# A change to a kernel

A Trainium2 kernel in raw Bass. Each change is traced through the code before it is run; then its result is given, and at the end why.

## The inputs

From the reference program:

~~~python
D_MODEL = 1024
BATCH = 1
SEQ = 512
DEPTH = 1
CHUNK = 64
Q_BLOCK = 128
EPS = 1e-6
NEG_INF = -1e30
MLA_HEADS = 8
MLA_Q_RANK = 384
MLA_KV_RANK = 256
MLA_NOPE_DIM = 64
MLA_ROPE_DIM = 32
MLA_V_DIM = 64
ROPE_BASE = 10000.0
SWA_Q_HEADS = 16
SWA_KV_HEADS = 2
SWA_GROUP = SWA_Q_HEADS // SWA_KV_HEADS
SWA_HEAD_DIM = 64
SWA_WINDOW = 128
SWA_WINDOW_CHUNKS = SWA_WINDOW // CHUNK
REL_BUCKETS = 32
REL_MAX_DIST = 128
D_FF = 2816
N_BRANCHES = 2
IN_SIZES = (MLA_Q_RANK, MLA_KV_RANK, MLA_ROPE_DIM,
            SWA_Q_HEADS * SWA_HEAD_DIM, SWA_KV_HEADS * SWA_HEAD_DIM, SWA_KV_HEADS * SWA_HEAD_DIM)
D_IN = sum(IN_SIZES)
IN_SPLIT_POINTS = tuple(int(s) for s in np.cumsum(IN_SIZES)[:-1])
MLA_OUT = MLA_HEADS * MLA_V_DIM
SWA_OUT = SWA_Q_HEADS * SWA_HEAD_DIM
kernel_name = "chunk_causal_hybrid_mla_swa_block"
_drawn_inputs = setup_inputs
def setup_inputs(seed: int = 0) -> dict:
    key = jax.random.key(seed)
    ks = jax.random.split(key, 24)
    def dense(k, fan_in, fan_out):
        return jax.random.normal(k, (DEPTH, fan_in, fan_out), jnp.float32) * fan_in ** -0.5
    def gain(k, dim):
        return 1.0 + 0.01 * jax.random.normal(k, (DEPTH, dim), jnp.float32)
    return {
        "x": jax.random.normal(ks[0], (BATCH, SEQ, D_MODEL), jnp.float32),
        "ffn1_norm": gain(ks[1], D_MODEL),
        "ffn1_w1": dense(ks[2], D_MODEL, D_FF),
        "ffn1_w3": dense(ks[3], D_MODEL, D_FF),
        "ffn1_w2": dense(ks[4], D_FF, D_MODEL),
        "mix_norm": gain(ks[5], D_MODEL),
        "w_in": dense(ks[6], D_MODEL, D_IN),
        "mla_q_norm": gain(ks[7], MLA_Q_RANK),
        "mla_w_uq": dense(ks[8], MLA_Q_RANK, MLA_HEADS * (MLA_NOPE_DIM + MLA_ROPE_DIM)),
        "mla_kv_norm": gain(ks[9], MLA_KV_RANK),
        "mla_w_ukv": dense(ks[10], MLA_KV_RANK, MLA_HEADS * (MLA_NOPE_DIM + MLA_V_DIM)),
        "rel_table": 0.5 * jax.random.normal(ks[11], (REL_BUCKETS, SWA_Q_HEADS), jnp.float32),
        "swa_sinks": 0.5 * jax.random.normal(ks[12], (DEPTH, SWA_Q_HEADS), jnp.float32),
        "w_gate": dense(ks[13], D_MODEL, N_BRANCHES * D_MODEL),
        "w_o_mla": dense(ks[14], MLA_OUT, D_MODEL),
        "w_o_swa": dense(ks[15], SWA_OUT, D_MODEL),
        "w_out": dense(ks[16], D_MODEL, D_MODEL),
        "ffn2_norm": gain(ks[17], D_MODEL),
        "ffn2_w1": dense(ks[18], D_MODEL, D_FF),
        "ffn2_w3": dense(ks[19], D_MODEL, D_FF),
        "ffn2_w2": dense(ks[20], D_FF, D_MODEL),
        "final_norm": 1.0 + 0.01 * jax.random.normal(ks[21], (D_MODEL,), jnp.float32),
    }
def setup_inputs(seed=0):
    import zlib
    import numpy as np
    out = dict(_drawn_inputs(seed))
    spreads = {}
    factors = {'ffn1_norm': 8.0,
     'mix_norm': 8.0,
     'mla_q_norm': 22.916,
     'mla_kv_norm': 25.453,
     'swa_sinks': 8.0,
     'ffn2_norm': 47.033,
     'final_norm': 30.078,
     'rel_table': 3.924}
    for name, (base, spread) in spreads.items():
        noise = np.random.default_rng([zlib.crc32(name.encode()), seed]).standard_normal(out[name].shape)
        drawn = base * np.exp(spread * noise) if base else spread * noise
        out[name] = __import__('jax').numpy.asarray(drawn.astype(out[name].dtype))
    for name, factor in factors.items():
        out[name] = (out[name] * factor).astype(out[name].dtype)
    return out
~~~

## The kernel

This version passes the check below. Parts that the changes do not touch are left out, as marked.

~~~python
import concourse.bass as bass
from concourse import mybir
from contextlib import ExitStack
import numpy as np
D, S, FF = 1024, 512, 2816
P = 128
KD = D // P
EPS = 1e-6
CHUNK = 64
NC = S // CHUNK
TT = S // P
NEG = -1e30
QR, KVR, ROPE, NOPE, VD = 384, 256, 32, 64, 64
MH = 8
SH, SKV, SD = 16, 2, 64
SG = SH // SKV
BUCKETS, MAX_DIST = 32, 128
BAND = 2 * CHUNK
NDIST = BAND + CHUNK - 1
PARTS = (8, 8, 6)
UNIT = 8 * P
STAGED, SPLIT = 4, 2
U_KS, U_VS, U_QS, U_LAT, U_KPE, U_UK, U_UV, U_UQ, U_GATE, U_OA, U_OB, U_OUT, U_MIX = (
    0, 1, 2, 10, 15, 16, 17, 18, 21, 37, 41, 49, 57)
G_QS, G_LAT, G_SUM, G_SPREAD, G_KPE, G_UK, G_UV, G_UQ, G_GATE, G_OA, G_OB, G_OUT, G_MIX = (
# ... lines 26 to 29 left out
UNITS = FFN2_U + FFN_UNITS
W_STEPS, M_STEPS = NC * 2, MH * TT
STEPS = W_STEPS + M_STEPS
def fillers():
    def halves(kind, t):
        return [(kind, t, 0), (kind, t, 1)]
    pieces = (halves("latent", 0) + halves("latent", 1) + halves("latent", 2) + [("sum", 0, "kv")]
# ... lines 37 to 39 left out
                 ("spread", 0, "q"), ("uv", 0, 0), ("round", 0, "q"), ("uv", 1, 0), ("rest", 0, "q"), ("uv", 2, 0),
                 ("uv", 3, 0), ("uq", 0, 0)])
    later = [("uq", h, 0) for h in range(1, MH)]
# ... lines 43 to 50 stand in the diff
            while at < len(todo) and (spent + cost[todo[at][0]] / 2) * steps < total * (n + 1):
                spent += cost[todo[at][0]]
                plan[-1].append(todo[at])
# ... lines 54 to 77 left out
def trunk_layer(nc, x_t, gains, ffn1_w1, ffn1_w3, ffn1_w2, ffn2_w1, ffn2_w3, ffn2_w2, w_in, w_kpe, w_uk,
# ... lines 79 to 82 left out
    bias_rows = nc.dram_tensor("bias_rows", [SH, CHUNK, NDIST], f32)
    with ExitStack() as ctx:
        def sb(name, shape, dt=f32, scope=ctx):
            return scope.enter_context(nc.sbuf_tensor(name, shape, dt))
        def sem(name):
            return ctx.enter_context(nc.semaphore(name))
# ... lines 89 to 94 left out
        rms = sb("rms", [P, S])
        acc = sb("acc", [P, 2, S])
        sq = sb("sq", [P, 2, S])
        diag = sb("diag", [P, TT, P])
        var, rstd, corr, minus_half = (sb(n, [P, TT]) for n in ("var", "rstd", "corr", "minus_half"))
        gain = sb("gain", [P, 4 * KD + 5, 1])
        idn = sb("idn", [P, P])
        one = sb("one", [P, P])
        rope_sb = sb("rope_sb", [P, S])
        mask_sb = sb("mask_sb", [P, P])
        bias = sb("bias", [P, SG // 2, SKV, BAND])
        sink = sb("sink", [P, 2, 4])
# ... lines 107 to 113 left out
            hot = sb("hot", [BUCKETS, NDIST], f32, ffn)
            rel = sb("rel", [BUCKETS, SH], f32, ffn)
            rel_rows = sb("rel_rows", [SH, NDIST], f32, ffn)
# ... lines 117 to 129 left out
        qs = sb("qs", [P, SG // 2, NC, 2, CHUNK], f32, mix)
        ks = sb("ks", [P, SKV, CHUNK + S], f32, mix)
        vband = sb("vband", [P, NC, P], f32, mix)
# ... lines 133 to 135 left out
        vs_t = probs[:, :, :].rearrange("p a b -> p (a b)")[:, 0:CHUNK + S]
        gsum = probs
        bank = [ctx.enter_context(nc.psum_tensor(f"bank{b}", [P, S], f32)) for b in range(8)]
        O_BANK, S_BANK, T_BANK, RMS_BANK, SUM_BANK = 2, 4, 6, 6, 7
        def filler_bank(r):
            return bank[(3, 0, 1)[(r - G_LAT[0]) % 3]]
        staged_in = [sem(f"staged_in{n}") for n in range(STAGED)]
# ... lines 143 to 150 stand in the diff
        rstd_step, diag_ready = sem("rstd_step"), sem("diag_ready")
        rms_banked, rms_ready = sem("rms_banked"), sem("rms_ready")
        tanh_done, silu_step, h_hi_done, h_ready = sem("tanh_done"), sem("silu_step"), sem("h_hi_done"), sem("h_ready")
        rel_banked, rel_copied, rows_out, bias_in = sem("rel_banked"), sem("rel_copied"), sem("rows_out"), sem("bias_in")
        lat_hi_done, lat_ready = sem("lat_hi_done"), sem("lat_ready")
        kpe_step, kpe_ready, ks_clear = sem("kpe_step"), sem("kpe_ready"), sem("ks_clear")
        vband_banked, vband_ready = sem("vband_banked"), sem("vband_ready")
        q_nope, q_ready = sem("q_nope"), sem("q_ready")
        s_ready, s_step, max_ready, exp_done = sem("s_ready"), sem("s_step"), sem("max_ready"), sem("exp_done")
        den_step, swa_rden = sem("den_step"), sem("swa_rden")
        swa_probs, mla_probs = sem("swa_probs"), sem("mla_probs")
        t_ready, t_read, pv_done, o_read = sem("t_ready"), sem("t_read"), sem("pv_done"), sem("o_read")
        swa_hi_done, swa_ready = sem("swa_hi_done"), sem("swa_ready")
# ... lines 164 to 170 stand in the diff
        norm_width = (D, D, KVR, QR, D, D)
        summed_at = {NORM_X1: (ss_ready, 1), NORM_MIX: (ss_ready, 2), NORM_KV: (grp_ready, MIX_G + G_SUM["kv"] + 1),
                     NORM_Q: (grp_ready, MIX_G + G_SUM["q"] + 1), NORM_X2: (ss_ready, 3), NORM_OUT: (ss_ready, 4)}
# ... lines 174 to 179 stand in the diff
            for i in range(first):
                body(i)
            if n - last - first == 1:
                body(first)
            elif n - last > first:
                with eng.Fori(first, n - last) as i:
                    body(i)
            for i in range(n - last, n):
                body(i)
# ... lines 189 to 191 left out
        def norm_rows(t):
            return slice(t * P, (t + 1) * P)
# ... lines 194 to 201 left out
        def _(sp):
            def load(src, u, i=0):
                wait_past(sp, lo_done, u - STAGED + 1 + 4 * i)
                cols = int(np.prod(src.shape[1:]))
                sp.dma_start(staged[:, u % STAGED, 0:cols], src).then_inc(staged_in[u % STAGED], 16)
            def ffn_loads(ub, w1, w3, w2):
                f0 = 0
                for nf in PARTS:
                    def up(i):
                        for j in range(2):
# ... lines 212 to 220 stand in the diff
                        for j in range(4):
                            load(w2[4 * i + j, :, f0 * P:(f0 + nf) * P], ub + j, i)
# ... lines 223 to 228 stand in the diff
                for pair in range(SG // 2):
                    src = bass.AP(bias_rows, (2 * pair + half) * CHUNK * NDIST + CHUNK - 1,
                                  [[NDIST - 1, CHUNK], [SG * CHUNK * NDIST, SKV], [1, BAND]])
                    sp.dma_start(bias[half * CHUNK:(half + 1) * CHUNK, pair], src).then_inc(bias_in, 16)
# ... lines 233 to 247 left out
                load(w_uq[t], u + U_UQ + t)
            loop(sp, 4, tiles_of(w_gate, U_GATE))
            loop(sp, 1, tiles_of(w_oa, U_OA))
# ... lines 251 to 267 stand in the diff
                pool.memset(acc[:, n % 2, :], 0.0).then_inc(acc_clear, 1)
            def add_square(n, t, i=0):
                s = sq_base[n] + t
                pool.wait_ge(acc_clear, n + 1)
                pool.wait_ge(sq_done, s + 1 + 4 * i)
                wait_past(pool, acc_done, s + 4 * i)
                pool.tensor_tensor(acc[:, n % 2, :], acc[:, n % 2, :], sq[:, s % 2, :], ALU.add)\
                    .then_inc(acc_done, 1)
# ... lines 276 to 282 left out
            def ffn_program(fb, n, of, bring=None):
                root(of)
                for p, nf in enumerate(PARTS):
                    def hidden_lo(i):
                        for j in range(2):
                            pool.wait_ge(h_hi_done, fb + j + 1 + 2 * i)
                            pool.tensor_tensor(h_lo[:, 2 * i + j, :], hid[:, (fb + j) % 2, :],
                                               h_hi[:, 2 * i + j, :].bitcast(f32), ALU.subtract)\
                                .then_inc(h_ready, 1)
                    loop(pool, nf // 2, hidden_lo)
                    fb += nf
# ... lines 294 to 300 stand in the diff
                pool.dma_start(bias_rows.ap(), src).then_inc(rows_out, 16)
            pool.memset(minus_half[:, :], -0.5).then_inc(half_ready, 1)
            clear_acc(NORM_X1)
# ... lines 304 to 306 left out
            pool.wait_ge(grp_ready, MIX_G)
            pool.memset(ks[:, :, :], 0.0).then_inc(ks_clear, 1)
# ... lines 309 to 315 left out
            def normalise(n):
                alone(swa_probs, n + 1)
                pool.wait_ge(swa_rden, n + 1)
                tiles = probs[:, n % 2, :].rearrange("p (t k) -> p t k", t=4)
                pool.tensor_tensor(tiles, tiles, rden[:, n % 2, :].unsqueeze(2).to_broadcast([P, 4, P]), ALU.mult)\
                    .then_inc(swa_probs, 1)
# ... lines 322 to 349 left out
            def summed_lo(i):
                for j in range(4):
                    pool.wait_ge(sum_hi_done, j + 1 + 4 * i)
                    pool.tensor_tensor(summed[:, 4 * i + j, 1, :], gsum[:, j % 2, :],
                                       summed[:, 4 * i + j, 0, :].bitcast(f32), ALU.subtract).then_inc(sum_ready, 1)
            loop(pool, 2, summed_lo)
            clear_acc(NORM_X2)
# ... lines 357 to 362 stand in the diff
            act.dma_start(hot[:, :], onehot).then_inc(rel_in, 16)
            act.dma_start(rel[:, :], rel_table).then_inc(rel_in, 16)
            def split_hi(u, i=0):
                if isinstance(i, int) and u + 4 * i >= UNITS:
                    return
                act.wait_ge(staged_in[u % STAGED], 16 * (u // STAGED + 1) + 16 * i)
                if u >= SPLIT:
                    act.wait_ge(grp_ready, groups_by(u - SPLIT) + 4 * i)
                else:
                    wait_past(act, grp_ready, u - SPLIT + 1 + 4 * i)
                nc.scalar.activation(w_hi[:, u % SPLIT, :], staged[:, u % STAGED, :], ACT.Copy).then_inc(hi_done, 1)
            def square(n, src, t, i=0):
                s = sq_base[n] + t
                nc.scalar.activation(sq[:, s % 2, :], src, ACT.Square).then_inc(sq_done, 1)
            def square_free(n, t, i=0):
                wait_past(act, acc_done, sq_base[n] + t - 1 + 4 * i)
            def scale_hi(layer, t, i=0):
                k = 4 * i + t
                nc.scalar.activation(xg_hi[:, k, :], x[:, k, :], ACT.Copy,
                                     scale=gain[:, layer * KD + k, :]).then_inc(xg_hi_done, 1)
# ... lines 383 to 389 left out
            def down_tiles(u, g, n, layer, i, final=False):
                for j in range(4):
                    split_hi(u + j + SPLIT, i)
                    if n is None:
                        continue
                    square_free(n, j, i)
                    act.wait_ge(grp_read, g + j + 1 + 4 * i)
# ... lines 397 to 402 stand in the diff
                        up_tile(u, g, fb, 0, i)
                        up_tile(u + 2, g + 2, fb + 1, 1, i)
                    if p == 0:
                        split_hi(u + SPLIT)
                        split_hi(u + 1 + SPLIT)
                        act.wait_ge(grp_read, g + 1)
                        nc.scalar.activation(silu[:, 0, :], a_rms[:, 0, :], ACT.Tanh, scale=0.5).then_inc(tanh_done, 1)
# ... lines 410 to 415 left out
                        loop(act, nf // 2, up)
                    u, g, fb = u + 2 * nf, g + 2 * nf, fb + nf
                    end = p == len(PARTS) - 1
# ... lines 419 to 442 stand in the diff
                if n >= 2:
                    act.wait_ge(t_ready, n - 1)
                if n < W_STEPS:
                    nc.scalar.activation(sinkd[:, n % 2, :], sinkd[:, n % 2, :], ACT.Exp)
                    for t in range(4):
                        e = nc.scalar.activation(probs[:, n % 2, t * P:(t + 1) * P], b[:, t * P:(t + 1) * P], ACT.Exp,
                                                 bias=nmax[:, n % 2, t:t + 1], accum_out=den[:, n % 2, t:t + 1])
                    e.then_inc(exp_done, 1)
                else:
                    keys = query_keys(m_step(n)[1])
                    nc.scalar.activation(probs[:, n % 2, 0:keys], b[:, 0:keys], ACT.Exp, bias=nmax[:, n % 2, 0:1],
                                         scale=M_SCALE, accum_out=den[:, n % 2, 0:1]).then_inc(exp_done, 1)
# ... lines 455 to 479 left out
            def filler(kind, t, part):
# ... lines 481 to 507 left out
                            split_hi(u + w + SPLIT)
                elif kind == "gate" and part == 1:
                    split_hi(u + U_GATE + t + SPLIT)
# ... lines 511 to 517 stand in the diff
            for n in range(STEPS):
                if n >= 1:
# ... lines 520 to 537 left out
            def ob_tiles(i):
                for j in range(4):
                    split_hi(u + U_OB + j + SPLIT, i)
                    act.wait_ge(sum_made, j + 1 + 4 * i)
                    nc.scalar.activation(summed[:, 4 * i + j, 0, :], gsum[:, j % 2, :], ACT.Copy)\
                        .then_inc(sum_hi_done, 1)
# ... lines 544 to 549 stand in the diff
                if isinstance(i, int) and u + 4 * i >= UNITS:
                    return
                dve.wait_ge(hi_done, u + 1 + 4 * i)
                nc.vector.tensor_tensor(w_lo[:, u % SPLIT, :], staged[:, u % STAGED, :],
                                        w_hi[:, u % SPLIT, :].bitcast(f32), ALU.subtract).then_inc(lo_done, 1)
# ... lines 555 to 561 left out
            def variance(n, b, signal):
                dve.wait_ge(*summed_at[n])
                nc.vector.tensor_scalar(var[:, :], b[:, 0:TT], 1.0 / norm_width[n], EPS, ALU.mult, ALU.add)\
                    .then_inc(signal, 1)
            def rstd_columns(n):
                step = 3 * n
                def done(ins):
                    nonlocal step
                    ins.then_inc(rstd_step, 1)
# ... lines 571 to 576 stand in the diff
                done(nc.vector.scalar_tensor_tensor(out=rstd[:, :], in0=corr[:, :], scalar=1.5, in1=rstd[:, :],
                                                    op0=ALU.add, op1=ALU.mult))
                nc.vector.tensor_tensor(diag[:, :, :], idn[:, :].unsqueeze(1).to_broadcast([P, TT, P]),
                                        rstd[:, :].unsqueeze(2).to_broadcast([P, TT, P]), ALU.mult)\
                    .then_inc(diag_ready, 1)
            def read_rms(n):
                dve.wait_ge(rms_banked, spread_at[n])
                nc.vector.tensor_copy(rms[:, :], bank[RMS_BANK][:, :]).then_inc(rms_ready, 1)
                dve.wait_ge(rms_ready, spread_at[n])
# ... lines 586 to 593 left out
            def read_b(g, f, j, i):
                dve.wait_ge(grp_ready, g + 1 + 4 * i)
                dve.wait_ge(silu_step, 2 * f + 2 + 4 * i)
                wait_past(dve, h_ready, f - 1 + 2 * i)
                nc.vector.tensor_tensor(hid[:, j, :], bank[g % 4][:, :], silu[:, j, :], ALU.mult).then_inc(grp_read, 1)
            def up_tile(u, g, f, j, i):
                split_lo(u + SPLIT, i)
                read_a(g, f, j, i)
                split_lo(u + 1 + SPLIT, i)
                read_b(g + 1, f, j, i)
# ... lines 604 to 622 stand in the diff
                        read_rms(n)
                        read_a(g, fb, 0, 0)
                        read_b(g + 1, fb, 0, 0)
                        up_tile(u + 2, g + 2, fb + 1, 1, 0)
                        with dve.Fori(1, nf // 2) as i:
                            up(i)
                    else:
                        loop(dve, nf // 2, up)
                    u, g, fb = u + 2 * nf, g + 2 * nf, fb + nf
                    end = p == len(PARTS) - 1
                    loop(dve, 2, lambda i: down_tiles(u, g, 0.25, layer if end else None, i),
                         last=1 if u + KD == UNITS else 0)
                    u, g = u + KD, g + KD
            split_lo(0)
# ... lines 637 to 676 stand in the diff
                def done(ins):
                    ins.then_inc(s_step, 1)
                    steps[0] += 1
                    dve.wait_ge(s_step, steps[0])
# ... lines 681 to 683 left out
                if n < W_STEPS:
                    c, half = n // 2, n % 2
# ... lines 686 to 703 left out
            def normalise(n):
                def done(ins):
                    ins.then_inc(den_step, 1)
                    dsteps[0] += 1
                    dve.wait_ge(den_step, dsteps[0])
                dve.wait_ge(exp_done, n + 1)
                if n < W_STEPS:
                    if n >= 2:
                        dve.wait_ge(swa_probs, n - 1)
                    done(nc.vector.tensor_tensor(den[:, n % 2, :], den[:, n % 2, :], sinkd[:, n % 2, :], ALU.add))
                    nc.vector.reciprocal(rden[:, n % 2, :], den[:, n % 2, :]).then_inc(swa_rden, 1)
                else:
                    keys = query_keys(m_step(n)[1])
                    if n < W_STEPS + 2:
                        dve.wait_ge(swa_probs, n - 1)
                    done(nc.vector.reciprocal(rden[:, n % 2, 0:1], den[:, n % 2, 0:1]))
                    nc.vector.tensor_scalar(probs[:, n % 2, 0:keys], probs[:, n % 2, 0:keys], rden[:, n % 2, 0:1],
                                            None, ALU.mult).then_inc(mla_probs, 1)
# ... lines 722 to 726 left out
            def filler(kind, t, part):
# ... lines 728 to 793 left out
                elif kind == "gate" and part == 1:
                    gg = g + G_GATE + t
                    dve.wait_ge(grp_ready, gg + 1)
                    nc.vector.tensor_tensor(gates[:, t // 2, t % 2, :], filler_bank(G_GATE + t)[:, :], rms[:, :],
# ... lines 798 to 807 stand in the diff
                if n + 2 < STEPS:
                    scores(n + 2)
# ... lines 810 to 827 left out
            def ob_tiles(i):
                for j in range(4):
# ... lines 830 to 833 left out
                    nc.vector.scalar_tensor_tensor(out=gates[:, k, 1, :], in0=gates[:, k, 1, :], scalar=1.0,
                                                   in1=bank[(g + G_OB + j) % 4][:, :], op0=ALU.add, op1=ALU.mult)\
                        .then_inc(grp_read, 1)
                    dve.wait_ge(grp_read, g + G_OB + j + 1 + 4 * i)
                    wait_past(dve, sum_ready, j - 1 + 4 * i)
                    nc.vector.tensor_tensor(gsum[:, j % 2, :], gates[:, k, 0, :], gates[:, k, 1, :], ALU.add)\
                        .then_inc(sum_made, 1)
            loop(dve, 2, ob_tiles, first=1)
            loop(dve, 2, lambda i: down_tiles(u + U_OUT, g + G_OUT, 0.5, 2, i))
            ffn_program(FFN2_U, FFN2_G, sum(PARTS), None, NORM_X2)
# ... lines 844 to 853 stand in the diff
                wh, wl = w_hi[:, u % SPLIT, w_cols], w_lo[:, u % SPLIT, w_cols]
                nc.tensor.matmul(o, wh, hi, start=start, stop=False)
                nc.tensor.matmul(o, wh, lo, start=False, stop=False)
                return nc.tensor.matmul(o, wl, hi, start=False, stop=stop)
            def unit_ready(u, i=0):
                pe.wait_ge(lo_done, u + 1 + 4 * i)
            def bank_free(g, i=0):
                wait_past(pe, grp_read, g - 3 + 4 * i)
                return bank[g % 4]
            def product(u, g, src, nk, i=0, arrive=None):
                unit_ready(u, i)
                o = bank_free(g, i)[:, :]
                for k in range(nk):
                    if arrive:
# ... lines 868 to 900 stand in the diff
                    else:
# ... lines 902 to 916 stand in the diff
                if n < 2:
                    pe.wait_ge(vband_ready, 2)
                    pe.wait_ge(grp_read, g + G_QS + 4 * (n + 1))
                else:
                    pe.wait_ge(exp_done, n - 1)
                if n < W_STEPS:
                    c, half = n // 2, n % 2
                    for j in range(2):
                        pair = 2 * half + j
                        last = nc.tensor.matmul(b[:, j * 2 * BAND:(j + 1) * 2 * BAND],
                                                qs[:, pair, c, :, :].rearrange("p a b -> p (a b)"),
                                                ks[:, :, c * CHUNK:c * CHUNK + BAND], start=True, stop=True)
                    last.then_inc(s_ready, 1)
                else:
                    h, i = m_step(n)
                    if i == 0:
                        pe.wait_ge(q_ready, h + 1)
                        pe.wait_ge(kpe_ready, MH)
# ... lines 935 to 945 stand in the diff
                    pe.wait_ge(rel_copied, 1)
                    for c in range(NC):
                        last = nc.tensor.transpose(bank[S_BANK + c // 4][:, (c % 4) * P:(c % 4 + 1) * P],
                                                   vs_t[:, c * CHUNK:c * CHUNK + BAND], idn[:, :])
# ... lines 950 to 956 stand in the diff
                    pe.wait_ge(swa_probs, n + 1)
                else:
                    pe.wait_ge(mla_probs, n - W_STEPS + 1)
                if n >= 2:
                    pe.wait_ge(t_read, n - 1)
                for t in range(4 if n < W_STEPS else m_step(n)[1] + 1):
                    to = (t % 2) * 2 + t // 2 if n < W_STEPS else t
                    last = nc.tensor.transpose(b[:, to * P:(to + 1) * P], probs[:, n % 2, t * P:(t + 1) * P], idn[:, :])
                last.then_inc(t_ready, 1)
            def swa_values(n):
                half = n % 2
# ... lines 968 to 1004 left out
            def filler(kind, t, part):
# ... lines 1006 to 1023 left out
                elif kind == "uv":
# ... lines 1025 to 1027 left out
                    for k in range(2):
# ... lines 1029 to 1032 left out
                        last = nc.tensor.matmul(o, cl, vh, start=False, stop=k == 1)
                    last.then_inc(grp_ready, 1)
                elif kind == "uq":
                    o = next_bank(G_UQ + t)[:, :]
                    pe.wait_ge(lat_ready, 5)
                    for k in range(3):
                        tile = 3 * t + k
                        unit_ready(u + U_UQ + tile // 8)
# ... lines 1041 to 1047 stand in the diff
                    scores(n + 2)
                transposes(n)
                for piece in PLAN[n + 1]:
# ... lines 1051 to 1058 left out
            for d in range(KD):
# ... lines 1060 to 1064 left out
                for k in range(4):
                    tile = d % 2 * 4 + k
                    last = three(o, slice(tile * P, (tile + 1) * P), uu, om[:, 0, k, :], om[:, 1, k, :], k == 0, k == 3)
                last.then_inc(grp_ready, 1)
            pe.wait_ge(swa_ready, KD)
            def ob_tiles(i):
                for j in range(4):
                    product(u + U_OB + j, g + G_OB + j, from_x, KD, i)
# ... lines 1073 to 1081 stand in the diff
            sum_squares(NORM_OUT)
            spread_rms(NORM_OUT)
def buckets():
    half = BUCKETS // 2
# ... lines 1086 to 1096 left out
    rope = np.concatenate([cos, cos, -sin, sin] * 2).astype(np.float32)
    mask = np.zeros((P, P), np.float32)
    mask[:CHUNK, CHUNK:] = NEG
    return dict(ident=np.eye(P, dtype=np.float32), ones=np.ones((P, P), np.float32), onehot=onehot, rope=rope, mask=mask)
# ... lines 1101 to 1128 left out
    sinks = np.repeat(a["swa_sinks"][0][head], CHUNK, axis=0)
# ... lines 1130 to 1133 left out
    out.update(w_in=tiles(big), w_kpe=kpe.reshape(KD, P, 2 * ROPE).transpose(1, 0, 2).reshape(P, -1),
               w_uk=uk.transpose(1, 0, 2).reshape(P, -1), w_uv=uv.reshape(P, -1), w_uq=uq.reshape(3, P, UNIT),
               w_gate=gate.reshape(16, P, D), w_oa=oa.reshape(4, P, UNIT), w_ob=tiles(ob), w_out=tiles(a["w_out"][0]),
               rel_table=a["rel_table"], sinks=sinks)
# ... lines 1138 to 1153 left out
~~~

## The check

Each version is built for the chip and then run in the instruction-level simulator with its race detector on. The run must end, and the outputs must be finite and agree with the reference within bounds. A version can fail by a data race, a semaphore race, a deadlock, NaN or inf, wrong values, a read of memory that it has not written, or a refusal by the build. The simulator fills memory that was never written with NaN and refuses most reads of bytes that still belong to an earlier tile. The race detector takes semaphore waits and drains, with what follows from them, as order. Queue order serves between TensorE's matmuls and transposes, except in the row-tile case below; on another engine it does not order a compute instruction's write after an earlier compute instruction's read, whatever the distance. It also counts as data races, when nothing orders them, two engines on one PSUM bank and 32-partition quadrant, reads included; two matmuls from different row tiles of one tiling mode into one bank and quadrant; and two Pool instructions in which different Q7 cores both read or both write the same 16 partitions, the cores being counted from each operand's start partition. A wait on an engine's compute instruction covers its earlier compute instructions. Most reads of SBUF or PSUM bytes last written under another tensor's name are refused, padding included.

## Change 1, to the kernel above

~~~diff
--- before.py
+++ after.py
@@ -43,8 +43,8 @@
     for t in range(2 * KD - 1):
         later += halves("gate", t)
     cost = dict(latent=12, kpe=12, sum=2, root=0, spread=4, round=0, rest=0, uk=6, uv=6, uq=9, gate=12)
-    plan = []
-    for todo, steps in ((pieces, W_STEPS - 2), (later, STEPS - W_STEPS + 3)):
+    plan = [pieces[:2]]
+    for todo, steps in ((pieces[2:], W_STEPS - 3), (later, STEPS - W_STEPS + 3)):
         total, spent, at = sum(cost[p[0]] for p in todo), 0, 0
         for n in range(steps):
             plan.append([])
@@ -143,8 +143,8 @@
         hi_done, lo_done = sem("hi_done"), sem("lo_done")
         grp_ready = sem("grp_ready")
         grp_read = sem("grp_read")
-        x_in = [sem(f"x_in{n}") for n in range(KD // 2)]
-        gain_in, const_in, rel_in, half_ready = sem("gain_in"), sem("const_in"), sem("rel_in"), sem("half_ready")
+        x_in = [sem(f"x_in{n}") for n in range(KD)]
+        gain_in, const_in, rel_in, half_ready, table_in = sem("gain_in"), sem("const_in"), sem("rel_in"), sem("half_ready"), sem("table_in")
         xg_hi_done, xg_ready = sem("xg_hi_done"), sem("xg_ready")
         sq_done, acc_done, acc_clear = sem("sq_done"), sem("acc_done"), sem("acc_clear")
         ss_ready, var_ready, root_ready = sem("ss_ready"), sem("var_ready"), sem("root_ready")
@@ -164,7 +164,8 @@
         om_hi_done, om_ready = sem("om_hi_done"), sem("om_ready")
         gate_tanh = sem("gate_tanh")
         sum_made, sum_hi_done, sum_ready = sem("sum_made"), sem("sum_hi_done"), sem("sum_ready")
-        final_made, out_sent = sem("final_made"), sem("out_sent")
+        out_scaled, dve_made, pool_made, out_sent = (
+            sem("out_scaled"), sem("dve_made"), sem("pool_made"), sem("out_sent"))
         NORM_TILES = (KD, KD, KVR // P, QR // P, KD, KD)
         NORM_X1, NORM_MIX, NORM_KV, NORM_Q, NORM_X2, NORM_OUT = range(6)
         sq_base = [sum(NORM_TILES[:n]) for n in range(7)]
@@ -174,6 +175,7 @@
         spread_at = {NORM_X1: 1, NORM_MIX: 2, NORM_X2: 3, NORM_OUT: 4}
         LATENT = {"kv": (NORM_KV, (0, 1)), "q": (NORM_Q, (2, 3, 4))}
         PLAN = fillers()
+        POOL_OUT = (6, 7)
         M_SCALE = float(NOPE + ROPE) ** -0.5
         FFNS = ((0, 0, 0, ffn1_w1, ffn1_w3, ffn1_w2), (FFN2_U, FFN2_G, sum(PARTS), ffn2_w1, ffn2_w3, ffn2_w2))
         def loop(eng, n, body, first=0, last=0):
@@ -212,9 +214,11 @@
                             load(w1[f0 + 2 * i + j], ub + 2 * j, i)
                             load(w3[f0 + 2 * i + j], ub + 2 * j + 1, i)
                             if isinstance(i, int) and ub + i == 0 and j == 0:
-                                for n in range(KD // 2):
-                                    sp.dma_start(x[:, 2 * n:2 * n + 2, :], x_t[:, 2 * n:2 * n + 2, :])\
-                                      .then_inc(x_in[n], 16)
+                                for k in range(1, KD):
+                                    sp.dma_start(x[:, k, :], x_t[:, k, :]).then_inc(x_in[k], 16)
+                                for to, of in ((one, ones), (idn, ident), (rope_sb, rope), (mask_sb, mask),
+                                               (sink, sinks)):
+                                    sp.dma_start(to.ap(), of).then_inc(const_in, 16)
                     loop(sp, nf // 2, up, first=1 if ub == 0 else 0)
                     ub += 2 * nf
                     def down(i):
@@ -223,6 +227,7 @@
                     loop(sp, KD // 4, down)
                     ub += KD
                     f0 += nf
+            sp.dma_start(x[:, 0, :], x_t[:, 0, :]).then_inc(x_in[0], 16)
             ffn_loads(0, ffn1_w1, ffn1_w3, ffn1_w2)
             sp.wait_ge(rows_out, 16)
             for half in range(2):
@@ -251,17 +256,14 @@
             loop(sp, 2, tiles_of(w_ob, U_OB))
             loop(sp, 2, tiles_of(w_out, U_OUT))
             ffn_loads(FFN2_U, ffn2_w1, ffn2_w3, ffn2_w2)
-            for n in range(KD // 2):
-                sp.wait_ge(final_made, 2 * n + 2)
-                sp.dma_start(out[:, 2 * n:2 * n + 2, :], x[:, 2 * n:2 * n + 2, :]).then_inc(out_sent, 16)
-            sp.wait_ge(out_sent, 16 * (KD // 2))
+            sends = ((dve_made, 2, 0, 2), (pool_made, 1, 6, 7), (dve_made, 4, 2, 4), (pool_made, 2, 7, 8),
+                     (dve_made, 5, 4, 5), (dve_made, 6, 5, 6))
+            for made, value, first, end in sends:
+                sp.wait_ge(made, value)
+                sp.dma_start(out[:, first:end, :], x[:, first:end, :]).then_inc(out_sent, 16)
+            sp.wait_ge(out_sent, 16 * len(sends))
         @block.gpsimd
         def _(pool):
-            pool.dma_start(idn[:, :], ident).then_inc(const_in, 16)
-            pool.dma_start(one[:, :], ones).then_inc(const_in, 16)
-            pool.dma_start(rope_sb[:, :], rope).then_inc(const_in, 16)
-            pool.dma_start(mask_sb[:, :], mask).then_inc(const_in, 16)
-            pool.dma_start(sink[:, :, :], sinks).then_inc(const_in, 16)
             def clear_acc(n):
                 if n >= 2:
                     pool.wait_ge(*summed_at[n - 2])
@@ -294,7 +296,11 @@
                     if p == 0 and bring:
                         bring()
                 clear_acc(n)
-                loop(pool, 2, lambda i: [add_square(n, t, i) for t in range(4)], first=1)
+                if n == NORM_OUT:
+                    for t in range(KD - 1):
+                        add_square(n, t)
+                else:
+                    loop(pool, 2, lambda i: [add_square(n, t, i) for t in range(4)], first=1)
             def send_bias_rows():
                 pool.wait_ge(rel_copied, 1)
                 src = rel_rows[:, :].unsqueeze(1).to_broadcast([SH, CHUNK, NDIST])
@@ -357,6 +363,10 @@
             loop(pool, 2, lambda i: [add_square(NORM_X2, t, i) for t in range(4)], first=1)
             ffn_program(sum(PARTS), NORM_OUT, NORM_X2)
             root(NORM_OUT)
+            pool.wait_ge(out_scaled, KD)
+            pool.wait_ge(rms_ready, spread_at[NORM_OUT])
+            for k in POOL_OUT:
+                pool.tensor_tensor(x[:, k, :], x[:, k, :], rms[:, :], ALU.mult).then_inc(pool_made, 1)
         @block.scalar
         def _(act):
             act.dma_start(gain[:, :, 0], gains).then_inc(gain_in, 16)
@@ -397,6 +407,10 @@
                     if layer is not None:
                         scale_hi(layer, j, i)
                     square(n, x[:, 4 * i + j, :], j, i)
+                    if n == NORM_OUT:
+                        k = 4 * i + j
+                        nc.scalar.activation(x[:, k, :], x[:, k, :], ACT.Copy, scale=gain[:, 3 * KD + k, :])\
+                            .then_inc(out_scaled, 1)
             def ffn_program(u, g, fb, n, layer):
                 for p, nf in enumerate(PARTS):
                     def up(i):
@@ -419,24 +433,23 @@
                     loop(act, 2, lambda i: down_tiles(u, g, n if end else None, layer, i),
                          last=1 if u + KD == UNITS else 0)
                     u, g = u + KD, g + KD
+            act.wait_ge(half_ready, 1)
+            nc.scalar.activation(corr[:, :], minus_half[:, :], ACT.Copy).then_inc(table_in, 1)
             split_hi(0)
             act.wait_ge(gain_in, 16)
             for k in range(KD):
-                act.wait_ge(x_in[k // 2], 16)
+                act.wait_ge(x_in[k], 16)
                 scale_hi(0, k)
+                if k == 2:
+                    split_hi(1)
+                if k >= 2:
+                    square_free(NORM_X1, k - 2)
+                    square(NORM_X1, x[:, k - 2, :], k - 2)
+            for k in (KD - 2, KD - 1):
                 square_free(NORM_X1, k)
                 square(NORM_X1, x[:, k, :], k)
-                if k == 3:
-                    split_hi(1)
             ffn_program(0, 0, 0, NORM_MIX, 1)
             u, g = MIX_U, MIX_G
-            for w in range(U_LAT):
-                split_hi(u + w + SPLIT)
-                if w == 4:
-                    act.wait_ge(vband_banked, 1)
-                    for half in range(2):
-                        nc.scalar.activation(vband[:, 4 * half:4 * half + 4, :].rearrange("p a b -> p (a b)"),
-                                             bank[S_BANK + half][:, :], ACT.Copy).then_inc(vband_ready, 1)
             def exponentials(n):
                 b = bank[S_BANK + n % 2]
                 act.wait_ge(max_ready, n + 1)
@@ -511,7 +524,15 @@
                     act.wait_ge(grp_read, g + G_GATE + t + 1)
                     nc.scalar.activation(gates[:, t // 2, t % 2, :], gates[:, t // 2, t % 2, :], ACT.Tanh,
                                          scale=0.5).then_inc(gate_tanh, 1)
-            exponentials(0)
+            for w in range(U_LAT):
+                if w == U_LAT - 1:
+                    exponentials(0)
+                split_hi(u + w + SPLIT)
+                if w == 4:
+                    act.wait_ge(vband_banked, 1)
+                    for half in range(2):
+                        nc.scalar.activation(vband[:, 4 * half:4 * half + 4, :].rearrange("p a b -> p (a b)"),
+                                             bank[S_BANK + half][:, :], ACT.Copy).then_inc(vband_ready, 1)
             exponentials(1)
             for piece in PLAN[0]:
                 filler(*piece)
@@ -544,6 +565,8 @@
             loop(act, 2, ob_tiles)
             loop(act, 2, lambda i: down_tiles(u + U_OUT, g + G_OUT, NORM_X2, 2, i))
             ffn_program(FFN2_U, FFN2_G, sum(PARTS), NORM_OUT, None)
+            act.wait_ge(rms_banked, spread_at[NORM_OUT])
+            nc.scalar.activation(rms[:, :], bank[RMS_BANK][:, :], ACT.Copy).then_inc(rms_ready, 1)
         @block.vector
         def _(dve):
             def split_lo(u, i=0):
@@ -571,6 +594,8 @@
                     step += 1
                     dve.wait_ge(rstd_step, step)
                 dve.wait_ge(root_ready, n + 1)
+                if n == 0:
+                    dve.wait_ge(table_in, 1)
                 done(nc.vector.tensor_tensor(corr[:, :], rstd[:, :], rstd[:, :], ALU.mult))
                 done(nc.vector.scalar_tensor_tensor(out=corr[:, :], in0=corr[:, :], scalar=-0.5, in1=var[:, :],
                                                     op0=ALU.mult, op1=ALU.mult))
@@ -604,19 +629,21 @@
             def down_tiles(u, g, factor, layer, i):
                 for j in range(4):
                     k = 4 * i + j
-                    split_lo(u + j + SPLIT, i)
                     dve.wait_ge(grp_ready, g + j + 1 + 4 * i)
                     nc.vector.scalar_tensor_tensor(out=x[:, k, :], in0=bank[(g + j) % 4][:, :], scalar=factor,
                                                    in1=x[:, k, :], op0=ALU.mult, op1=ALU.add).then_inc(grp_read, 1)
+                    split_lo(u + j + SPLIT, i)
                     if layer is not None:
                         scale_lo(layer, j, i)
-            def ffn_program(u, g, fb, layer, n):
+            def ffn_program(u, g, fb, layer, n, bring=None):
                 for p, nf in enumerate(PARTS):
                     def up(i):
                         up_tile(u, g, fb, 0, i)
                         up_tile(u + 2, g + 2, fb + 1, 1, i)
                     if p == 0:
                         split_lo(u + SPLIT)
+                        if bring:
+                            bring()
                         variance(n, bank[SUM_BANK], var_ready)
                         rstd_columns(n)
                         split_lo(u + 1 + SPLIT)
@@ -637,40 +664,14 @@
             dve.wait_ge(gain_in, 16)
             for k in range(KD):
                 scale_lo(0, k)
-                if k == 3:
+                if k == 2:
                     split_lo(1)
-            dve.wait_ge(rel_banked, 1)
-            nc.vector.tensor_copy(rel_rows[:, :], bank[S_BANK][0:SH, 0:NDIST]).then_inc(rel_copied, 1)
-            dve.wait_ge(const_in, 16 * 5)
-            ffn_program(0, 0, 0, 1, NORM_X1)
+            def relative_bias():
+                dve.wait_ge(rel_banked, 1)
+                nc.vector.tensor_copy(rel_rows[:, :], bank[S_BANK][0:SH, 0:NDIST]).then_inc(rel_copied, 1)
+                dve.wait_ge(const_in, 16 * 5)
+            ffn_program(0, 0, 0, 1, NORM_X1, relative_bias)
             u, g = MIX_U, MIX_G
-            for w in range(U_LAT):
-                if w == 0:
-                    split_lo(u + SPLIT)
-                    variance(NORM_MIX, bank[SUM_BANK], var_ready)
-                    rstd_columns(NORM_MIX)
-                if w == 1:
-                    split_lo(u + 1 + SPLIT)
-                    read_rms(NORM_MIX)
-                    b = bank[(g + U_KS) % 4]
-                    dve.wait_ge(ks_clear, 1)
-                    for h in range(SKV):
-                        rows = slice(h * SD, (h + 1) * SD)
-                        e = nc.vector.tensor_tensor(ks[rows, h, CHUNK:CHUNK + S], b[rows, :], rms[rows, :], ALU.mult)
-                    e.then_inc(grp_read, 1)
-                    dve.wait_ge(grp_ready, g + U_VS + 1)
-                    nc.vector.memset(vs_t[:, 0:CHUNK], 0.0)
-                    nc.vector.tensor_tensor(vs_t[:, CHUNK:CHUNK + S], bank[(g + U_VS) % 4][:, :], rms[:, :], ALU.mult)\
-                        .then_inc(grp_read, 1)
-                if w >= U_QS:
-                    dve.wait_ge(grp_ready, g + w + 1)
-                    t = w - U_QS
-                    nc.vector.scalar_tensor_tensor(out=qs[:, t // 2, :, t % 2, :],
-                                                   in0=bank[(g + w) % 4][:, :].rearrange("p (c q) -> p c q", c=NC),
-                                                   scalar=float(SD) ** -0.5,
-                                                   in1=rms[:, :].rearrange("p (c q) -> p c q", c=NC),
-                                                   op0=ALU.mult, op1=ALU.mult).then_inc(grp_read, 1)
-                    split_lo(u + w + SPLIT)
             steps = [0]
             def scores(n):
                 b = bank[S_BANK + n % 2]
@@ -798,10 +799,38 @@
                                             ALU.mult)\
                         .then_inc(grp_read, 1)
                     split_lo(u + U_GATE + t + SPLIT)
-            dve.wait_ge(bias_in, 16 * SG)
-            scores(0)
+            for w in range(U_LAT):
+                if w == 0:
+                    split_lo(u + SPLIT)
+                    variance(NORM_MIX, bank[SUM_BANK], var_ready)
+                    rstd_columns(NORM_MIX)
+                if w == 1:
+                    split_lo(u + 1 + SPLIT)
+                    read_rms(NORM_MIX)
+                    b = bank[(g + U_KS) % 4]
+                    dve.wait_ge(ks_clear, 1)
+                    for h in range(SKV):
+                        rows = slice(h * SD, (h + 1) * SD)
+                        e = nc.vector.tensor_tensor(ks[rows, h, CHUNK:CHUNK + S], b[rows, :], rms[rows, :], ALU.mult)
+                    e.then_inc(grp_read, 1)
+                    dve.wait_ge(grp_ready, g + U_VS + 1)
+                    nc.vector.memset(vs_t[:, 0:CHUNK], 0.0)
+                    nc.vector.tensor_tensor(vs_t[:, CHUNK:CHUNK + S], bank[(g + U_VS) % 4][:, :], rms[:, :], ALU.mult)\
+                        .then_inc(grp_read, 1)
+                if w == U_LAT - 1:
+                    dve.wait_ge(bias_in, 16 * SG)
+                    scores(0)
+                if w >= U_QS:
+                    dve.wait_ge(grp_ready, g + w + 1)
+                    t = w - U_QS
+                    nc.vector.scalar_tensor_tensor(out=qs[:, t // 2, :, t % 2, :],
+                                                   in0=bank[(g + w) % 4][:, :].rearrange("p (c q) -> p c q", c=NC),
+                                                   scalar=float(SD) ** -0.5,
+                                                   in1=rms[:, :].rearrange("p (c q) -> p c q", c=NC),
+                                                   op0=ALU.mult, op1=ALU.mult).then_inc(grp_read, 1)
+                    split_lo(u + w + SPLIT)
+            normalise(0)
             scores(1)
-            normalise(0)
             for piece in PLAN[0]:
                 filler(*piece)
             for n in range(STEPS):
@@ -844,10 +873,9 @@
             variance(NORM_OUT, bank[SUM_BANK], var_ready)
             rstd_columns(NORM_OUT)
             dve.wait_ge(rms_banked, spread_at[NORM_OUT])
-            for k in range(KD):
-                nc.vector.scalar_tensor_tensor(out=x[:, k, :], in0=x[:, k, :], scalar=gain[:, 3 * KD + k, :],
-                                               in1=bank[RMS_BANK][:, :], op0=ALU.mult, op1=ALU.mult)\
-                    .then_inc(final_made, 1)
+            dve.wait_ge(out_scaled, KD)
+            for k in range(KD - len(POOL_OUT)):
+                nc.vector.tensor_tensor(x[:, k, :], x[:, k, :], bank[RMS_BANK][:, :], ALU.mult).then_inc(dve_made, 1)
         @block.tensor
         def _(pe):
             def three(o, w_cols, u, hi, lo, start, stop):
@@ -868,33 +896,52 @@
                         pe.wait_ge(arrive[0], arrive[1] + k + 1)
                     last = three(o, slice(k * P, (k + 1) * P), u, *src(k), k == 0, k == nk - 1)
                 last.then_inc(grp_ready, 1)
+            def pair_product(u, g, src, nk, i=0, arrive=None):
+                for half in range(2):
+                    for j in range(2):
+                        if half == 0:
+                            unit_ready(u + j, i)
+                            bank_free(g + j, i)
+                        for k in range(half * nk // 2, (half + 1) * nk // 2):
+                            if arrive and j == 0:
+                                pe.wait_ge(arrive[0], arrive[1] + k + 1)
+                            last = three(bank[(g + j) % 4][:, :], slice(k * P, (k + 1) * P), u + j, *src(k),
+                                         k == 0, k == nk - 1)
+                        if half == 1:
+                            last.then_inc(grp_ready, 1)
             def from_x(k):
                 return xg_hi[:, k, :], xg_lo[:, k, :]
             def from_hidden(k):
                 return h_hi[:, k, :], h_lo[:, k, :]
             def sum_squares(n, b=None, signal=None):
                 b, signal = (bank[SUM_BANK], ss_ready) if b is None else (b, signal)
-                pe.wait_ge(acc_done, sq_base[n + 1])
+                pe.wait_ge(acc_done, sq_base[n + 1] - (n == NORM_OUT))
+                if n == NORM_OUT:
+                    pe.wait_ge(sq_done, sq_base[n + 1])
                 for t in range(TT):
                     last = nc.tensor.matmul(b[:, t:t + 1], acc[:, n % 2, norm_rows(t)], one[:, 0:1],
-                                            start=True, stop=True)
+                                            start=True, stop=n != NORM_OUT)
+                    if n == NORM_OUT:
+                        last = nc.tensor.matmul(b[:, t:t + 1], sq[:, (sq_base[n + 1] - 1) % 2, norm_rows(t)],
+                                                one[:, 0:1], start=False, stop=True)
                 last.then_inc(signal, 1)
             def spread_rms(n, b=None, signal=None):
                 b, signal = (bank[RMS_BANK], rms_banked) if b is None else (b, signal)
                 pe.wait_ge(diag_ready, n + 1)
                 nc.tensor.matmul(b[:, :], one[:, :], diag[:, :, :].rearrange("p a b -> p (a b)"),
                                  start=True, stop=True).then_inc(signal, 1)
-            def ffn_program(u, g, fb, layer, n):
+            def ffn_program(u, g, fb, layer, n, bring=None):
                 for p, nf in enumerate(PARTS):
                     def up(i):
                         for j in range(4):
                             product(u + j, g + j, from_x, KD, i)
                     if p == 0:
-                        product(u, g, from_x, KD, arrive=(xg_ready, KD * layer))
+                        pair_product(u, g, from_x, KD, arrive=(xg_ready, KD * layer))
+                        if bring:
+                            bring()
                         sum_squares(n)
-                        product(u + 1, g + 1, from_x, KD)
+                        product(u + 2, g + 2, from_x, KD)
                         spread_rms(n)
-                        product(u + 2, g + 2, from_x, KD)
                         product(u + 3, g + 3, from_x, KD)
                         with pe.Fori(1, nf // 2) as i:
                             up(i)
@@ -902,15 +949,17 @@
                         loop(pe, nf // 2, up)
                     u, g = u + 2 * nf, g + 2 * nf
                     def down(i):
-                        for j in range(4):
-                            product(u + j, g + j, from_hidden, nf, i, arrive=(h_ready, fb) if j == 0 else None)
+                        pair_product(u, g, from_hidden, nf, i, arrive=(h_ready, fb))
+                        for j in (2, 3):
+                            product(u + j, g + j, from_hidden, nf, i)
                     loop(pe, KD // 4, down)
                     u, g, fb = u + KD, g + KD, fb + nf
-            pe.wait_ge(rel_in, 32)
-            nc.tensor.matmul(bank[S_BANK][0:SH, 0:NDIST], rel[:, :], hot[:, :], start=True, stop=True)\
-                .then_inc(rel_banked, 1)
-            pe.wait_ge(const_in, 16 * 5)
-            ffn_program(0, 0, 0, 0, NORM_X1)
+            def relative_bias():
+                pe.wait_ge(rel_in, 32)
+                nc.tensor.matmul(bank[S_BANK][0:SH, 0:NDIST], rel[:, :], hot[:, :], start=True, stop=True)\
+                    .then_inc(rel_banked, 1)
+                pe.wait_ge(const_in, 16 * 5)
+            ffn_program(0, 0, 0, 0, NORM_X1, relative_bias)
             u, g = MIX_U, MIX_G
             def scores(n):
                 b = bank[S_BANK + n % 2]
@@ -935,11 +984,11 @@
                     rows = slice(0, NOPE + ROPE)
                     nc.tensor.matmul(b[:, 0:query_keys(i)], qm[rows, h, norm_rows(i)], km[rows, h, 0:query_keys(i)],
                                      start=True, stop=True).then_inc(s_ready, 1)
-            for w in range(U_LAT):
-                product(u + w, g + w, from_x, KD, arrive=(xg_ready, KD) if w == 0 else None)
-                if w == 0:
-                    sum_squares(NORM_MIX)
-                if w == 1:
+            pair_product(u, g, from_x, KD, arrive=(xg_ready, KD))
+            sum_squares(NORM_MIX)
+            for w in range(U_QS, U_LAT):
+                product(u + w, g + w, from_x, KD)
+                if w == U_QS:
                     spread_rms(NORM_MIX)
                 if w == 3:
                     pe.wait_ge(grp_read, g + U_VS + 1)
@@ -950,7 +999,6 @@
                     last.then_inc(vband_banked, 1)
                 if w == U_LAT - 2:
                     scores(0)
-            scores(1)
             def transposes(n):
                 b = bank[T_BANK + n % 2]
                 if n < W_STEPS:
@@ -1041,7 +1089,9 @@
                         last = three(o, slice((tile % 8) * P, (tile % 8 + 1) * P), u + U_UQ + tile // 8,
                                      *latent(2 + k), k == 0, k == 2)
                     last.then_inc(grp_ready, 1)
-            for piece in PLAN[0]:
+            filler(*PLAN[0][0])
+            scores(1)
+            for piece in PLAN[0][1:]:
                 filler(*piece)
             for n in range(STEPS):
                 if n + 2 < STEPS:
@@ -1073,9 +1123,9 @@
             def from_sum(k):
                 return summed[:, k, 0, :], summed[:, k, 1, :]
             def out_tiles(i):
-                for j in range(4):
-                    product(u + U_OUT + j, g + G_OUT + j, from_sum, KD, i,
-                            arrive=(sum_ready, 0) if j == 0 else None)
+                pair_product(u + U_OUT, g + G_OUT, from_sum, KD, i, arrive=(sum_ready, 0))
+                for j in (2, 3):
+                    product(u + U_OUT + j, g + G_OUT + j, from_sum, KD, i)
             loop(pe, 2, ob_tiles)
             loop(pe, 2, out_tiles)
             ffn_program(FFN2_U, FFN2_G, sum(PARTS), 2, NORM_X2)
~~~

### Trace

1. Hunks in order.
- `fillers`: `PLAN[0]` is fixed to the two halves of latent 0; the plan length stays 1 + 13 + 35 = 49.
- Semaphores: `x_in` per tile, `table_in`, `out_scaled`, `dve_made`, `pool_made`; `POOL_OUT = (6, 7)`.
- SP: x loads one tile each, x tile 0 first; five constant loads move from Pool to SP; six output sends.
- Pool: `NORM_OUT` adds 7 squares; final multiply of x tiles 6 and 7 by `rms`.
- ACT: in-place gain scaling of x in `down_tiles`; warm-up Copy into `corr`; squares lag two tiles; `exponentials(0)` enters the unit loop; final copy of `bank[RMS_BANK]` into `rms`.
- DVE: wait on `table_in`; `split_lo` moves after the x update; `relative_bias` as `bring`; `scores(0)` at w = 9; `normalise(0)` before `scores(1)`; final multiply of tiles 0 to 5 from `bank[RMS_BANK]`.
- PE: `pair_product`; `sum_squares(NORM_OUT)` takes a second matmul from `sq`; `spread_rms` moves one product later; `scores(1)` after the first filler.

2. Plan. The first list has `pieces[2:]` over 13 steps, and one fixed entry precedes it. The total equals the old 14 + 35, so `PLAN[n + 1]` reaches index 48 at n = 47.

3. Loads. `x_in[0]` is issued before `ffn_loads`, `x_in[1..7]` after units 0 and 1. ACT waits `x_in[k]` at 16 before `scale_hi(0, k)`. `const_in` still gets five increments of 16, and PE and DVE wait `16 * 5` inside `relative_bias`, before `sum_squares` reads `one` and before `rstd_columns` reads `idn`. The Trainium skill, "DMA: Bandwidth & Descriptors", allows plain copies from SP; a cast would not be allowed, and the declarations of the sources are left out.

4. Warm-up. ACT waits `half_ready` 1, reads `minus_half` written by the Pool memset, and writes `corr`. DVE's first write of `corr` stands behind `dve.wait_ge(table_in, 1)` at n = 0. That line orders the two writes.

5. Lagged squares. At k = 2, `square_free(NORM_X1, 0)` waits past -1 and square 0 goes to `sq[:, 0]`. At k = 4, square 2 waits `acc_done` 1 before reusing slot 0. The tail loop does squares 6 and 7 with waits 5 and 6. All eight increments of `sq_done` arrive in the old order.

6. Does `pair_product` deadlock at the start? PE needs `lo_done` 1, `xg_ready` 1 to 4, then `lo_done` 2, then `xg_ready` 5 to 8. ACT issues `split_hi(1)` at k = 2 and DVE `split_lo(1)` at k = 2, neither behind `grp_ready`. PE then raises `grp_ready` to 1 and 2. Banks 0 and 1 hold one group each, so the two `start=True` matmuls clear different banks.

7. First FFN part. DVE `split_lo(2)` waits `hi_done` 3, which ACT gives after `grp_ready` 1. PE runs the bias matmul into bank 4, DVE copies it after `rel_banked` 1. PE runs `sum_squares`, then `product(2)` into bank 2 with `lo_done` 3 and a `grp_read` wait below zero. `spread_rms` waits `diag_ready` 1, which DVE gives before `split_lo(3)`. `product(3)` uses bank 3 and needs `lo_done` 4, given before `read_rms`. No cycle forms. In the second FFN, `bank_free(g + 2)` waits `grp_read` g - 1, already given by the `out` tiles.

8. `down` pairs. The pair needs `lo_done` u + 2. DVE gives units u and u + 1 in the last `up_tile`, before `read_b`. On trip i = 1 the pair needs unit u + 5, split at j = 3 of trip 0 after `grp_ready` g + 4, which PE gave before the pair. For j = 0, DVE waits `grp_ready` g + 1, updates x, then splits u + 2, whose `split_hi` waited `grp_ready` for unit u. The weight slot u % 2 is free by then: in the pair, unit u's last matmuls carry the first increment.

9. Mix start. The pair covers ks and vs, then `sum_squares`, `product(u + 2)` with `lo_done` u + 3 from w = 0, then `spread_rms`. DVE at w = 1 splits u + 3 and reads `rms`. At w = 8 PE runs `scores(0)` after `grp_read` g + `G_QS` + 4. DVE at w = 9 runs `scores(0)`, ACT `exponentials(0)`, then `split_hi(u + 11)` after `grp_ready` for unit u + 9. PE's `product(u + 9)` needs `lo_done` u + 10 from w = 7. The first latent half needs units up to u + 11, split by DVE at w = 9. `scores(1)` follows with `grp_read` g + `G_QS` + 8. The filler bodies are left out; the printed waits close.

10. `NORM_OUT` sum. `sq_base` is 0, 8, 16, 18, 21, 29, 37. Pool adds squares 29 to 35, so `acc_done` ends at 36, matching `37 - 1`. The last `square_free` waits 29 + 7 - 1 = 35. PE waits `sq_done` 37 and reads `sq[:, 0]`, square 36. Per t the start matmul and the accumulating one are adjacent, so the next start clears bits only after column t is finished. The sum is complete.

11. In-place gain on ACT. `square(n, x[:, k])` reads x, and the next ACT instruction writes `x[:, k, :]`. No wait on `sq_done` stands between them. The check states that queue order outside TensorE does not order a write after an earlier read. The Copy also reads the same bytes, but it is a separate instruction from the square. The first such pair is k = 0 of the last `down_tiles` of the second FFN. The waits before the square (`square_free`, `grp_read`) precede both instructions and order nothing between them. This is a write-after-read race on `x[:, 0, :]`, present on every schedule.

12. Final reads of bank 6. ACT waits `rms_banked` 4 and copies `bank[RMS_BANK][:, :]`. DVE waits `rms_banked` 4 and `out_scaled` 8, then reads `bank[RMS_BANK][:, :]` six times. `out_scaled` 8 comes from instructions before ACT's copy, so it does not cover the copy. DVE does not wait `rms_ready` 4. The Trainium skill, "PSUM — Partial Sum Buffer", states that two engines on one bank and quadrant collide, read against read included. ScalarE and VectorE both read all four quadrants of bank 6 unordered: a second race, independent of step 11.

13. Pool tail. `rms_ready` reaches 4 from ACT's copy after DVE's three. Pool reads `rms` in SBUF, which is legal, after `rms_ready` 4 and `out_scaled` 8. The two Pool multiplies start at partition 0 in every operand, so each core keeps its own 16 partitions.

14. Sends. Tiles 0-1 after `dve_made` 2, 6 after `pool_made` 1, 2-3 after 4, 7 after `pool_made` 2, 4 after 5, 5 after 6. All eight tiles are covered and `out_sent` is awaited at 96.

15. Weighing. No deadlock or count mismatch appears in the printed lines, so the run should reach the last FFN. There the ACT write of `x[:, k, :]` after the square's read has no semaphore, and it is met first. The bank 6 conflict between ACT and DVE follows and would be reported even if the first passed. Both are data races, so the forecast is a failure by data race.

Verdict before the run: it fails with a data race (chance of passing: 3 in 100).

### Result

The version failed with a data race.

~~~text
PsumBankConflict: PSUM bank conflict (core 0): DVE READ(bank6) and the earlier Activation READ(bank6) both use PSUM bank 6, partitions 0-31, and nothing orders them: the earlier instruction is Activation instruction #593 and engine DVE is only synchronized with Activation instructions through #592.
Prior Instruction I-2970 : ACT Activation wait:S[rms_banked]>=4 out=[dt.float32@rms_set:[[512, 128], [1, 512]]] in=[dt.float32@bank6_set:[[512, 128], [1, 512]], 0, 1, 0] func=ActivationFunctionType.Copy  update:S[rms_ready]++1
Current Instruction I-5004 : DVE TensorTensor wait:S[out_scaled]>=8 out=[dt.float32@x_set:[[4096, 128], [1, 512]]] in=[dt.float32@x_set:[[4096, 128], [1, 512]], dt.float32@bank6_set:[[512, 128], [1, 512]]] op=AluOpType.mult  update:S[dve_made]++1
~~~

## Trying a fix

Step 12 found it: Activation #593 is the `rms_ready` copy reading `bank6`; DVE's `dve_made` multiply waits `out_scaled` 8, covering only #592. DVE needs `rms_ready` 4. Step 11's unreported square-then-overwrite has no wait or explicit drain between the two instructions, so a `sq_done` wait is put there too.

~~~diff
--- before.py
+++ after.py
@@ -410,4 +410,5 @@
                     if n == NORM_OUT:
                         k = 4 * i + j
+                        act.wait_ge(sq_done, sq_base[n] + k + 1)
                         nc.scalar.activation(x[:, k, :], x[:, k, :], ACT.Copy, scale=gain[:, 3 * KD + k, :])\
                             .then_inc(out_scaled, 1)
@@ -873,5 +874,5 @@
             variance(NORM_OUT, bank[SUM_BANK], var_ready)
             rstd_columns(NORM_OUT)
-            dve.wait_ge(rms_banked, spread_at[NORM_OUT])
+            dve.wait_ge(rms_ready, spread_at[NORM_OUT])
             dve.wait_ge(out_scaled, KD)
             for k in range(KD - len(POOL_OUT)):
~~~

Three DVE copies and ACT's last one bring `rms_ready` to 4, so DVE's multiplies follow ACT's read of bank 6, and that read follows PE's matmul through `rms_banked`. ACT never waits for those multiplies, so no cycle forms. The added waits count `sq_done` 30 to 37 in ACT's own order, with `i` a Python integer in this final loop. What remains is a fault in the output tail or in left-out lines, which the first message may have hidden. Chance of passing: 88 in 100.

The patched version passed the check.

The run confirms that waiting for `rms_ready` 4 cures the bank 6 conflict in the simulator; the patched version was not run on a chip. DVE's multiplies give up their overlap with ACT's copy, which was the collision itself. The `sq_done` wait is not proven: the failing version reached the tail without a report on that pair. It delays each scaling until its square has completed.

## Why change 1 failed

The deciding rule comes from the check's description and from the Trainium skill, "PSUM — Partial Sum Buffer": two engines may not access one bank and 32-partition quadrant at once, read against read included. Before the change only DVE read that bank at the end, so waiting for PE alone sufficed.

A chip would be harmed where the two reads overlap: that page reports a collision error, status 1004, and mostly wrong data for colliding readers.

The trace in hindsight. Step 12 decided it and names the reported pair. The final step ranked another cause first: step 15 is false in "it is met first", for the run went past all eight scalings with no report on them. Step 11 is right that no wait stands between the square and the scaling. Why the check did not report that pair is shown neither by the printed lines nor by the message, and the patched version puts a wait there, so its pass does not settle step 11's race. Steps 3 and 9 rested on left-out declarations and filler bodies; the patched version's pass settles that no fault came from them in the simulator. Step 9's "units up to u + 11" is one unit too high by the unit table: the five units from `U_LAT` 10 up to `U_KPE` 15 serve five latent tiles, so the first half needs unit u + 10, which DVE splits at w = 8. The outcome did not turn on it.

To carry over. When a change lets a second engine touch a PSUM bank and 32-partition quadrant, check that semaphores order the two accesses, reads against reads included. A shared wait on the matmul's semaphore orders neither reader against the other, and two engines' reads of one bank and quadrant collide when they run at the same time.
